# A change to a kernel

A Trainium2 kernel in Tile for eight cores. Each change is traced through the code before it is run; then its result is given, and at the end why.

## The inputs

From the reference program:

~~~python
D_MODEL = 2048
BATCH = 1
SEQ = 512
DEPTH = 1
N_MIXERS = 4
D_FF = 4 * D_MODEL
EPS = 1e-6
NEG = -1e30
FORCE = 1e30
CONV_WIDTH = 31
NSA_HEADS = 16
NSA_HEAD_DIM = D_MODEL // NSA_HEADS
NSA_KV_GROUPS = 4
NSA_HPG = NSA_HEADS // NSA_KV_GROUPS
CMP_BLOCK = 32
CMP_STRIDE = 16
SEL_BLOCK = 64
SEL_TOPK = 16
WINDOW = 512
NSA_Q_CHUNK = 32
POOL_WINDOWS = (2, 4, 8, 16)
POOL_GROUPS = len(POOL_WINDOWS)
POOL_GROUP_DIM = D_MODEL // POOL_GROUPS
MLA_HEADS = 16
MLA_NOPE_DIM = 128
MLA_ROPE_DIM = 64
MLA_V_DIM = 128
MLA_Q_RANK = 512
MLA_KV_RANK = 256
ROPE_THETA = 10000.0
MLA_Q_CHUNK = 128
N_USES = tuple((DEPTH - m + N_MIXERS - 1) // N_MIXERS for m in range(N_MIXERS))
kernel_name = "hybrid_conv_nsa_pool_mla_trunk"
~~~

The reference program's inputs, by name, type and shape, before any split over the cores:

~~~text
x: bfloat16 [1, 512, 2048]
c: bfloat16 [1, 2048]
ada_w: bfloat16 [1, 2048, 12288]
ada_b: bfloat16 [1, 12288]
norm1_g: bfloat16 [1, 2048]
norm2_g: bfloat16 [1, 2048]
mlp_w1: bfloat16 [1, 2048, 8192]
mlp_w2: bfloat16 [1, 8192, 2048]
final_g: bfloat16 [2048]
conv_w_in: bfloat16 [1, 2048, 4096]
conv_b_in: bfloat16 [1, 4096]
conv_w_dw: bfloat16 [1, 31, 2048]
conv_b_dw: bfloat16 [1, 2048]
conv_ln_g: bfloat16 [1, 2048]
conv_ln_b: bfloat16 [1, 2048]
conv_w_out: bfloat16 [1, 2048, 2048]
conv_b_out: bfloat16 [1, 2048]
nsa_w_q: bfloat16 [0, 2048, 2048]
nsa_w_kv_cmp: bfloat16 [0, 2048, 1024]
nsa_w_kv_slc: bfloat16 [0, 2048, 1024]
nsa_w_kv_win: bfloat16 [0, 2048, 1024]
nsa_cmp_pe: bfloat16 [0, 2, 32, 128]
nsa_cmp_w1: bfloat16 [0, 2, 32, 128, 128]
nsa_cmp_w2: bfloat16 [0, 2, 128, 128]
nsa_w_gate: bfloat16 [0, 2048, 48]
nsa_b_gate: bfloat16 [0, 48]
nsa_w_o: bfloat16 [0, 2048, 2048]
pool_w: bfloat16 [0, 4, 512, 512]
pool_b: bfloat16 [0, 2048]
pool_scale: bfloat16 [0, 2048]
mla_w_dq: bfloat16 [0, 2048, 512]
mla_q_norm_g: bfloat16 [0, 512]
mla_w_uq: bfloat16 [0, 512, 3072]
mla_w_dkv: bfloat16 [0, 2048, 320]
mla_kv_norm_g: bfloat16 [0, 256]
mla_w_uk: bfloat16 [0, 256, 2048]
mla_w_uv: bfloat16 [0, 256, 2048]
mla_w_o: bfloat16 [0, 2048, 2048]
~~~

## The kernel

This version passes the check below. Lines that stand in the diff are not repeated here, as marked.

~~~python
# ... lines 1 to 4 stand in the diff
CORES = ("core_a", "core_b", "hbm")
BF = mybir.dt.bfloat16
F32 = mybir.dt.float32
# ... lines 8 to 13 stand in the diff
EPS = 1e-6
XW = 32 + T + 4
def input_shard_spec():
    s = {}
    s["c"] = (None, CORES)
    s["ada_w"] = (None, CORES, None)
    s["norm2_g"] = (None, CORES)
    s["mlp_w1"] = (None, None, CORES)
    s["mlp_w2"] = (None, CORES, None)
    s["final_g"] = (CORES,)
    s["conv_w_dw"] = (None, None, CORES)
    s["conv_b_dw"] = (None, CORES)
    s["conv_ln_g"] = (None, CORES)
    s["conv_ln_b"] = (None, CORES)
    s["conv_w_out"] = (None, None, CORES)
# ... lines 29 to 35 stand in the diff
    for j in range(4):
        for m in range(8):
            k = 30 - 4 * m - j
            if k >= 0:
                t[k, 160 + j * 8 + m] = 0.5
    return t
def kernel(tc, ins, outs):
    nc = tc.nc
    out = outs[0]
    x = ins["x"][0]
    sp, act, pool, dve, pe = nc.sync, nc.scalar, nc.gpsimd, nc.vector, nc.tensor
    from contextlib import ExitStack
    es = ExitStack()
    with es:
        sb = es.enter_context(tc.sbuf_pool(name="sb", bufs=1))
# ... lines 51 to 57 stand in the diff
                    mybir.DependencyClass.Sync, mybir.DependencyReason.DATA), reason="order of the DMA queues")
        r_ada = sb.tile([128, 2, 8, 16], F32, name="r_ada")
        r_own = sb.tile([128, 8, 6], F32, name="r_own")
        r_g2 = sb.tile([128, 8, 2], F32, name="r_g2")
        r_ln = [sb.tile([128, 8, 4], F32, name=f"r_ln{c}") for c in range(NCH)]
        r_rms = [sb.tile([128, 8, 2], F32, name=f"r_rms{c}") for c in range(NCH)]
        r_vy = [sb.tile([128, 8, 2 * TC], BF, name=f"r_vy{c}") for c in range(NCH)]
        r_zf = [sb.tile([128, 8, 520], BF, name=f"r_zf{c}") for c in range(NCH)]
        shared = [r_ada[:], r_own[:], r_g2[:]] + [t[:] for g in (r_ln, r_rms, r_vy, r_zf) for t in g]
        cc = es.enter_context(tc.collective(replica_groups=[list(range(8))], shared_outs=shared, sems=25))
        sems = iter(cc.sems)
        def gather(dst, src):
            sem = next(sems)
            n = cc.remote_dma_broadcast_einops(dst, src, remote_sem=sem, repeat="R p f -> S p R f")
            cc.wait_inc(sem, n, acquire=[dst])
        def alltoall(dst, src):
            sem = next(sems)
            n = cc.remote_dma_broadcast_einops(dst, src, remote_sem=sem, rearrange="R p S f -> S p R f")
# ... lines 76 to 160 stand in the diff
            t = wk.tile([128, 16], F32, name="s_ada")
            done = dve.tensor_copy(t[:], pm[:])
            gather(r_ada[:, slot, :, :], t[:])
            return done
# ... lines 165 to 212 stand in the diff
            s1 = sb.tile([128, 16], BF, name="s1")
            dve.tensor_copy(s1[:], sh1[:])
            pc = pt.tile([128, 4], F32, name="pc", tag="sm")
            for h in range(2):
                for i in range(2):
                    for k in range(16):
                        pe.matmul(pc[:, 2 * h + i:2 * h + i + 1], win[:, k, h, i * 128:i * 128 + 128], s1[:, k:k + 1],
# ... lines 220 to 240 stand in the diff
            sq = wk.tile([128, 2, TC], BF, name="sq")
            for i in range(2):
                cp = pt.tile([128, TC], F32, name="cp", tag="tp")
                for m in range(8):
                    for g in range(4):
                        c0 = 32 + c * TC - 4 * m
# ... lines 247 to 254 stand in the diff
            for f, src in enumerate((u2s[c], sq)):
                for b in range(2):
                    for i in range(2):
                        pe.matmul(st[:, 2 * f + b:2 * f + b + 1], src[:, i, b * 128:(b + 1) * 128], ones[:],
                                  start=i == 0, stop=i == 1)
            ss = wk.tile([128, 4], F32, name="ss")
            dve.tensor_copy(ss[:], st[:])
            gather(r_ln[c][:], ss[:])
        def ln_rows(c):
            t = wk.tile([128, 4], F32, name="lnt")
            dve.tensor_reduce(t[:], r_ln[c][:].rearrange("p r f -> p f r"), axis=AX.X, op=OP.add)
            m2 = wk.tile([128, 2], F32, name="m2")
            dve.tensor_mul(m2[:], t[:, 0:2], t[:, 0:2])
            var = wk.tile([128, 2], F32, name="var")
            dve.scalar_tensor_tensor(var[:], t[:, 2:4], EPS, m2[:], OP.add, OP.subtract)
# ... lines 270 to 281 stand in the diff
                dve.tensor_mul(t1[:], u2s[c][:, i, :], bc[:, 0, :])
                t2 = wk.tile([128, TC], F32, name="t2", tag="t2")
                dve.tensor_sub(t2[:], t1[:], bc[:, 1, :])
                act.activation(vsend[c][:, i, :], t2[:], AF.Silu, bias=v2[:, 10 + i:11 + i], scale=v2[:, 8 + i:9 + i])
                gather(rv[:, :, i, :], vsend[c][:, i, :])
        own = sb.tile([128, 8], F32, name="own")
        a2 = sb.tile([128, 2], F32, name="a2")
        gb = sb.tile([128, 2], F32, name="gb")
        g2d = sb.tile([128, 2, 128], BF, name="g2d")
        zsend = [sb.tile([128, 2 * (TC + 1)], BF, name=f"zsend{c}") for c in range(NCH)]
        x1b = sb.tile([128, 2, T], BF, name="x1b")
        def own_mods(secs, dst):
# ... lines 294 to 300 stand in the diff
        def own_vectors():
            p2 = pt.tile([128, 64], BF, name="p2", tag="sm")
            pe.transpose(p2[:, 0:22], vec2[:], cst[0:22, 0:22])
            dve.tensor_copy(v2[:], p2[:, 0:22])
        def own_x():
            for i in range(2):
                pp = pt.tile([128, 4, 128], BF, name="ppo", tag="tp")
                for q in range(4):
                    pe.transpose(pp[:, q, :], xo[:, q, i * 128:(i + 1) * 128], ident)
                act.copy(xoT[:, i, :], pp[:].rearrange("p q t -> p (q t)"))
        def own_mods_use():
            o = own[:, 0:6]
            dve.tensor_reduce(o, r_own[:].rearrange("p r f -> p f r"), axis=AX.X, op=OP.add)
            dve.tensor_add(o, o, v2[:, 14:20])
            dve.scalar_tensor_tensor(a2[:], own[:, 4:6], 1.0, v2[:, 0:2], OP.add, OP.mult)
            dve.tensor_mul(gb[:], own[:, 0:2], v2[:, 12:14])
            for i in range(2):
                dve.tensor_copy(zsend[0][:, i * (TC + 1) + TC:i * (TC + 1) + TC + 1], own[:, 2 + i:3 + i])
                dve.tensor_scalar_add(xoT[:, i, :], xoT[:, i, :], gb[:, i:i + 1])
        def g2_use():
            o = own[:, 6:8]
            dve.tensor_reduce(o, r_g2[:].rearrange("p r f -> p f r"), axis=AX.X, op=OP.add)
            dve.tensor_add(o, o, v2[:, 20:22])
            for i in range(2):
                dve.tensor_scalar_mul(g2d[:, i, :], ident, own[:, 6 + i:7 + i])
        def w_out(c):
            W = TC + 1 if c == 0 else TC
# ... lines 328 to 346 stand in the diff
                for i in range(2):
                    pe.matmul(st[:, b:b + 1], sq[:, i, b * 128:(b + 1) * 128], ones[:], start=i == 0, stop=i == 1)
            ss = wk.tile([128, 2], F32, name="ss2")
            dve.tensor_copy(ss[:], st[:])
            gather(r_rms[c][:], ss[:])
        def rms_rows(c):
            t = wk.tile([128, 2], F32, name="rmt")
            dve.tensor_reduce(t[:], r_rms[c][:].rearrange("p r f -> p f r"), axis=AX.X, op=OP.add)
# ... lines 355 to 367 stand in the diff
                dve.tensor_mul(t1[:], acc[:, 0:TC], rb[:])
# ... lines 369 to 391 stand in the diff
            c, o = t0 // TC, t0 % TC
            return r_vy[c][:, :, 2 * o:2 * o + 2 * n]
        def f_view(q):
            t0, n = GR[q]
            c, b = t0 // TC, (t0 % TC) // 128
            return r_zf[c][:, :, b * 258:b * 258 + 258 * (n // 128)]
        ysend = {}
        w2 = []
        def mlp2(q, part):
            t0, n = GR[q]
            if part == 0:
                ysend[q] = sb.tile([128, 8, 2, n], BF, name=f"ysend{q}", tag=("X", "win", "ys2")[q])
            i = part
            for s in range(8):
                d = 2 * s + i
                acc = ps.tile([128, n], F32, name="acc2", tag="mm")
                for k in range(8):
                    pe.matmul(acc[:], w2[d // 8][:, k, (d % 8) * 128:(d % 8) * 128 + 128], hidb[:, k, t0:t0 + n],
                              start=k == 0, stop=k == 7)
                (dve.tensor_copy if s % 2 else act.copy)(ysend[q][:, s, i, :], acc[:])
            alltoall(y_view(q)[:, :, i * n:i * n + n], ysend[q][:, :, i, :])
        U16 = mybir.dt.uint16
        def reduce_out(q):
            t0, n = GR[q]
            nb = n // 128
            fs = wk.tile([128, 2, 258], BF, name="fs")
            yv = y_view(q).rearrange("p r (i t) -> p r i t", i=2)
            for b in range(nb):
                acc = ps.tile([128, 256], F32, name="accf", tag="mm")
                for i in range(2):
                    o = acc[:, i * 128:(i + 1) * 128]
                    pe.matmul(o, x1b[:, i, t0 + b * 128:t0 + b * 128 + 128], ident, start=True, stop=False)
                    for r in range(8):
                        pe.matmul(o, yv[:, r, i, b * 128:b * 128 + 128], g2d[:, i, :], start=False, stop=r == 7)
                junk = wk.tile([128, 256], BF, name="junk2")
                act.activation(junk[:], acc[:], AF.Square, accum_out=fs[:, b, 256:258].bitcast(F32))
                dve.tensor_mul(fs[:, b, 0:256], acc[:], fg[:])
            gather(f_view(q).bitcast(U16), fs[:, 0:nb, :].rearrange("p b f -> p (b f)").bitcast(U16))
        def store(q):
            t0, n = GR[q]
            for b in range(n // 128):
                v = f_view(q)[:, :, b * 258:b * 258 + 258]
                t = wk.tile([128, 1], F32, name="fst")
                stat = v[:, :, 256:258].bitcast(F32)
                dve.tensor_reduce(t[:], stat.rearrange("p r o -> p (o r)"), axis=AX.X, op=OP.add)
                dve.tensor_scalar(t[:], t[:], 1.0 / 2048, EPS, OP.mult, OP.add)
                rf = wk.tile([128, 1], F32, name="rf")
                pool.tensor_tensor(rf[:], t[:], mhalf[:, 0:1], OP.pow)
# ... lines 440 to 499 stand in the diff
        mlp2(1, 0)
        reduce_out(0)
        mlp2(1, 1)
        store(0)
        mlp2(2, 0)
        reduce_out(1)
        mlp2(2, 1)
        store(1)
        reduce_out(2)
        store(2)
~~~

## The check

Each version is built for the chip and then run in the instruction-level simulator with its race detector on. The run must end, and the outputs must be finite and agree with the reference within bounds. A version can fail by a data race, a semaphore race, a deadlock, NaN or inf, wrong values, a read of memory that it has not written, or a refusal by the build. The simulator fills memory that was never written with NaN and refuses most reads of bytes that still belong to an earlier tile. Tile gives a tile its slot at its first write; tiles of one tag take their slots in the order in which the code first writes them, while other ready work may be reordered; a deadlock over slots is found when the kernel is built.

## Change 1, to the kernel above

~~~diff
--- before.py
+++ after.py
@@ -1,4 +1,5 @@
 import numpy as np
+from ml_dtypes import bfloat16 as BF_NP
 import concourse.bass as bass
 import concourse.tile as tile
 from concourse import mybir
@@ -8,6 +9,7 @@
 AF = mybir.ActivationFunctionType
 OP = mybir.AluOpType
 AX = mybir.AxisListType
+E = mybir.EngineType
 T = 512
 TC = 256
 NCH = T // TC
@@ -29,7 +31,7 @@
     s["conv_b_out"] = (None, CORES)
     return s
 def _table():
-    t = np.zeros((128, 192), np.float32)
+    t = np.zeros((128, 192), BF_NP)
     t[:, :128] = np.eye(128)
     for p in range(128):
         t[p, 128 + p % 32] = 1.0
@@ -51,7 +53,7 @@
         wk = es.enter_context(tc.sbuf_pool(name="wk", bufs=2))
         ps = es.enter_context(tc.psum_pool(name="ps", bufs=4))
         pt = es.enter_context(tc.psum_pool(name="pt", bufs=2))
-        es.enter_context(tc.manual_schedule(engines={mybir.EngineType.PE, mybir.EngineType.Pool, mybir.EngineType.SP}))
+        es.enter_context(tc.manual_schedule(engines={E.PE, E.Pool, E.SP, E.DVE, E.Activation}))
         def after(later, *earlier):
             for e in earlier:
                 tc.add_manual_dep(later.ins, e.ins.name, mybir.DependencyInfo(
@@ -76,85 +78,71 @@
             cc.wait_inc(sem, n, acquire=[dst])
         xall = sb.tile([128, 4, 2048], BF, name="xall", tag="bigA")
         xt = [xall[:, t, :] for t in range(4)]
-        sp.dma_start(xt[0], x[0:128, :])
-        sp.dma_start(xt[1], x[128:256, :])
         ada = ins["ada_w"][0].rearrange("(k p) n -> p k n", p=128)
         adas = {}
-        def load_ada(sec):
+        pend = []
+        def load(dst, src, gate=None, depth=3):
+            ld = sp.dma_start(dst, src)
+            if gate is not None:
+                after(ld, gate)
+            if depth and len(pend) >= depth:
+                after(ld, pend[-depth])
+            pend.append(ld)
+            return ld
+        def load_x(t, **kw):
+            load(xt[t], x[t * 128:(t + 1) * 128, :], **kw)
+        def load_ada(sec, **kw):
             t = sb.tile([128, 2, 2048], BF, name=f"ada{sec}", tag="ada", bufs=3)
             adas[sec] = t
-            return [sp.dma_start(t[:, k, :], ada[:, k, sec * 2048:(sec + 1) * 2048]) for k in range(2)]
-        load_ada(1)
-        act.preload_act_table(AF.Silu)
+            for k in range(2):
+                load(t[:, k, :], ada[:, k, sec * 2048:(sec + 1) * 2048], **kw)
+        win = sb.tile([128, 16, 2, 256], BF, name="win", tag="win")
+        win_d = ins["conv_w_in"][0].rearrange("(k p) (h n) -> p k h n", p=128, h=2)
+        def load_win(k0, k1, **kw):
+            for h in range(2):
+                load(win[:, k0:k1, h, :], win_d[:, k0:k1, h, bass.ds(pid * 256, 256)], **kw)
         tab = nc.inline_tensor(_table(), name="tab")
         cst = sb.tile([128, 192], BF, name="cst")
-        pool.dma_start(cst[:], tab[:, :])
-        idf = sb.tile([128, 128], F32, name="idf")
-        pool.dma_start(idf[:], tab[:, 0:128])
         ident = cst[:, 0:128]
-        vec1 = sb.tile([50, 128], BF, name="vec1")
-        act.dma_start(vec1[0:2, :], ins["c"][0].rearrange("(k p) -> k p", p=128))
-        act.dma_start(vec1[2:18, :], ins["norm1_g"][0].rearrange("(k p) -> k p", p=128))
-        act.dma_start(vec1[18:50, :], ins["ada_b"][0, 0:4096].rearrange("(k p) -> k p", p=128))
+        vecc = sb.tile([2, 128], BF, name="vecc")
+        vec1 = sb.tile([48, 128], BF, name="vec1")
         wd = sb.tile([31, 256], BF, name="wd")
-        act.dma_start(wd[:], ins["conv_w_dw"][0])
+        vec2 = sb.tile([22, 128], BF, name="vec2")
+        row2 = lambda a: a.rearrange("(i p) -> i p", p=128)
+        act.dma_start(cst[:], tab[:, :])
+        act.dma_start(vecc[:], row2(ins["c"][0]))
+        act.preload_act_table(AF.Silu)
+        load_ada(1, depth=0)
+        load_x(0, depth=0)
+        pool.dma_start(vec1[0:16, :], ins["norm1_g"][0].rearrange("(k p) -> k p", p=128))
+        pool.dma_start(vec1[16:48, :], ins["ada_b"][0, 0:4096].rearrange("(k p) -> k p", p=128))
+        pool.dma_start(wd[:], ins["conv_w_dw"][0])
+        pool.dma_start(vec2[0:2, :], row2(ins["norm2_g"][0]))
+        pool.dma_start(vec2[6:8, :], row2(ins["conv_b_dw"][0]))
+        pool.dma_start(vec2[8:10, :], row2(ins["conv_ln_g"][0]))
+        pool.dma_start(vec2[10:12, :], row2(ins["conv_ln_b"][0]))
+        pool.dma_start(vec2[12:14, :], row2(ins["conv_b_out"][0]))
         pid = sp.partition_id()
-        win = sb.tile([128, 16, 2, 256], BF, name="win", tag="win")
-        win_d = ins["conv_w_in"][0].rearrange("(k p) (h n) -> p k h n", p=128, h=2)
-        def load_win(q):
-            for h in range(2):
-                sp.dma_start(win[:, 4 * q:4 * q + 4, h, :],
-                             win_d[:, 4 * q:4 * q + 4, h, bass.ds(pid * 256, 256)])
-        load_win(0)
-        load_win(1)
+        load_win(0, 2, depth=0)
         ones = sb.tile([128, 1], BF, name="ones")
         dve.memset(ones[:], 1.0 / 2048)
         mhalf = sb.tile([128, 4], F32, name="mhalf")
         dve.memset(mhalf[:], -0.5)
         X = sb.tile([128, 8, XW], BF, name="X", tag="X")
         dve.memset(X[:, :, 0:40], 0.0)
-        p1 = pt.tile([128, 64], BF, name="p1", tag="sm")
-        pe.transpose(p1[:, 0:50], vec1[:], cst[0:50, 0:50])
-        v1 = sb.tile([128, 50], F32, name="v1")
-        dve.tensor_copy(v1[:], p1[:, 0:50])
+        pc_ = pt.tile([128, 2], BF, name="pc_", tag="sm")
+        pe.transpose(pc_[:], vecc[:], cst[0:2, 0:2])
         cs = sb.tile([128, 2], BF, name="cs")
-        act.activation(cs[:], v1[:, 0:2], AF.Silu)
-        pw = pt.tile([128, 64], F32, name="pw", tag="sm")
-        for j in range(4):
-            for g in range(8):
-                pe.matmul(pw[32 * j:32 * j + 32, 8 * g:8 * g + 8], wd[:, 32 * g:32 * g + 32],
-                          cst[0:31, 160 + 8 * j:168 + 8 * j], start=True, stop=True)
-        wt = sb.tile([128, 64], F32, name="wt")
-        dve.tensor_copy(wt[:], pw[:])
-        wc = sb.tile([128, 64, 32], BF, name="wc")
-        ssq = sb.tile([128, 4, 2], F32, name="ssq")
-        rs1 = sb.tile([128, 4], F32, name="rs1")
-        hT = sb.tile([128, 16, T], BF, name="hT", tag="bigB")
-        xoT = sb.tile([128, 2, T], F32, name="xoT")
-        def norm_x(t):
-            junk = wk.tile([128, 2, 1024], BF, name="junk", tag="o")
-            act.activation(junk[:, 0, :], xt[t][:, 0:1024], AF.Square, accum_out=ssq[:, t, 0:1])
-            dve.scalar_tensor_tensor(junk[:, 1, :], xt[t][:, 1024:2048], 1.0, xt[t][:, 1024:2048], OP.mult, OP.mult,
-                                     accum_out=ssq[:, t, 1:2])
-            ms = wk.tile([128, 1], F32, name="ms")
-            dve.tensor_add(ms[:], ssq[:, t, 0:1], ssq[:, t, 1:2])
-            dve.tensor_scalar(ms[:], ms[:], 1.0 / 2048, EPS, OP.mult, OP.add)
-            pool.tensor_tensor(rs1[:, t:t + 1], ms[:], mhalf[:, 0:1], OP.pow)
-            dve.tensor_scalar_mul(xt[t], xt[t], rs1[:, t:t + 1])
-        def transpose_x(t):
-            for g in range(2):
-                pp = pt.tile([128, 8, 128], BF, name="pp", tag="tp")
-                for k in range(8):
-                    pe.transpose(pp[:, k, :], xt[t][:, (8 * g + k) * 128:(8 * g + k + 1) * 128], ident)
-                (dve.tensor_copy if g else act.copy)(hT[:, 8 * g:8 * g + 8, t * 128:(t + 1) * 128], pp[:])
-        norm_x(0)
-        norm_x(1)
-        transpose_x(0)
-        def ada_cols(dst, sec):
-            for b in range(16):
-                for k in range(2):
+        act.activation(cs[:], pc_[:], AF.Silu)
+        p1 = pt.tile([128, 48], BF, name="p1", tag="sm")
+        pe.transpose(p1[:], vec1[:], cst[0:48, 0:48])
+        v1 = sb.tile([128, 48], F32, name="v1")
+        dve.tensor_copy(v1[:], p1[:])
+        def ada_cols(dst, sec, first=True):
+            for k in range(2):
+                for b in range(16):
                     pe.matmul(dst[:, b:b + 1], adas[sec][:, k, b * 128:(b + 1) * 128], cs[:, k:k + 1],
-                              start=k == 0, stop=k == 1)
+                              start=first and k == 0 and b == 0, stop=k == 1, skip_group_check=True)
         def mod_gather(slot, sec):
             pm = pt.tile([128, 16], F32, name="pm1", tag="sm")
             ada_cols(pm[:], sec)
@@ -165,48 +153,89 @@
         def mod_sum(slot, sec):
             m = sb.tile([128, 16], F32, name=f"mod{sec}")
             dve.tensor_reduce(m[:], r_ada[:, slot, :, :].rearrange("p r f -> p f r"), axis=AX.X, op=OP.add)
-            dve.tensor_add(m[:], m[:], v1[:, 18 + 16 * sec:34 + 16 * sec])
+            dve.tensor_add(m[:], m[:], v1[:, 16 + 16 * sec:32 + 16 * sec])
             return m
         sent = mod_gather(0, 1)
-        transpose_x(1)
-        sc1 = mod_sum(0, 1)
+        load_win(2, 4, gate=sent, depth=0)
+        load_x(1, depth=0)
+        load_win(4, 8, depth=0)
+        load_win(8, 12, depth=5)
+        load_win(12, 16, depth=5)
+        load_ada(0, depth=4)
+        load_x(2)
+        ssq = sb.tile([128, 4], F32, name="ssq")
+        rs1 = sb.tile([128, 4], F32, name="rs1")
+        rsb = sb.tile([128, T], F32, name="rsb")
+        hT = sb.tile([128, 16, T], BF, name="hT", tag="bigB")
+        xoT = sb.tile([128, 2, T], F32, name="xoT")
         a1 = sb.tile([128, 16], F32, name="a1")
-        dve.scalar_tensor_tensor(a1[:], sc1[:], 1.0, v1[:, 2:18], OP.add, OP.mult)
-        after(sp.dma_start(xt[2], x[256:384, :]), sent)
-        sp.dma_start(xt[3], x[384:512, :])
-        load_win(2)
-        load_win(3)
-        load_ada(0)
+        def square_x(t):
+            junk = wk.tile([128, 2048], BF, name="junk", tag="o")
+            act.activation(junk[:], xt[t], AF.Square, accum_out=ssq[:, t:t + 1])
+        def scale_t(dst, pp, k0, n):
+            dve.tensor_tensor(dst, pp, a1[:, k0:k0 + n].unsqueeze(2).broadcast_to([128, n, 128]), OP.mult)
+        def transpose_x(t, pieces=1, between=None):
+            pps = []
+            for g in range(2):
+                pp = pt.tile([128, 8, 128], BF, name="pp", tag="tp")
+                for k in range(8):
+                    pe.transpose(pp[:, k, :], xt[t][:, (8 * g + k) * 128:(8 * g + k + 1) * 128], ident)
+                pps.append(pp)
+            if between:
+                between()
+            for g in range(2):
+                n = 8 // pieces if g == 0 else 8
+                for k in range(0, 8, n):
+                    scale_t(hT[:, 8 * g + k:8 * g + k + n, t * 128:(t + 1) * 128], pps[g][:, k:k + n, :], 8 * g + k, n)
+        def start_scale():
+            sc1 = mod_sum(0, 1)
+            dve.scalar_tensor_tensor(a1[:], sc1[:], 1.0, v1[:, 0:16], OP.add, OP.mult)
+        def row_scale(c):
+            ms = wk.tile([128, 2], F32, name="ms")
+            dve.tensor_scalar(ms[:], ssq[:, 2 * c:2 * c + 2], 1.0 / 2048, EPS, OP.mult, OP.add)
+            pool.tensor_tensor(rs1[:, 2 * c:2 * c + 2], ms[:], mhalf[:, 0:2], OP.pow)
+            h = halves(rs1[:, 2 * c:2 * c + 2], 2)
+            bc = pt.tile([128, TC], F32, name="bcr", tag="sm")
+            for b in range(2):
+                bcast(bc[:, b * 128:(b + 1) * 128], h, b)
+            act.copy(rsb[:, c * TC:(c + 1) * TC], bc[:])
+        def halves(col, n):
+            h = wk.tile([128, 2, 4], BF, name="hl")
+            dve.tensor_copy(h[:, 0, 0:n], col)
+            dve.tensor_sub(h[:, 1, 0:n], col, h[:, 0, 0:n])
+            return h
+        def bcast(dst, h, b):
+            for q in range(2):
+                pe.matmul(dst, h[:, q, b:b + 1].broadcast_to([128, 128]), ident, start=q == 0, stop=q == 1)
+        wc = sb.tile([128, 64, 32], BF, name="wc")
+        def conv_weights():
+            pw = pt.tile([128, 64], F32, name="pw", tag="sm")
+            for j in range(4):
+                for g in range(8):
+                    pe.matmul(pw[32 * j:32 * j + 32, 8 * g:8 * g + 8], wd[:, 32 * g:32 * g + 32],
+                              cst[0:31, 160 + 8 * j:168 + 8 * j], start=True, stop=True)
+            wt = sb.tile([128, 64], F32, name="wt")
+            dve.tensor_copy(wt[:], pw[:])
+            dve.tensor_tensor(wc[:], cst[:, 128:160].unsqueeze(1).broadcast_to([128, 64, 32]),
+                              wt[:].unsqueeze(2).broadcast_to([128, 64, 32]), OP.mult)
         xo = sb.tile([128, 4, 256], BF, name="xo")
-        sp.dma_start(xo[:], x.rearrange("(t p) d -> p t d", p=128)[:, :, bass.ds(pid * 256, 256)])
-        vec2 = sb.tile([22, 128], BF, name="vec2")
-        row2 = lambda a: a.rearrange("(i p) -> i p", p=128)
-        act.dma_start(vec2[0:2, :], row2(ins["norm2_g"][0]))
-        sp.dma_start(vec2[2:6, :], ins["conv_b_in"][0].rearrange("(h n) -> h n", h=2)[:, bass.ds(pid * 256, 256)]
-                     .rearrange("h (i p) -> h i p", p=128))
-        act.dma_start(vec2[6:8, :], row2(ins["conv_b_dw"][0]))
-        act.dma_start(vec2[8:10, :], row2(ins["conv_ln_g"][0]))
-        act.dma_start(vec2[10:12, :], row2(ins["conv_ln_b"][0]))
-        act.dma_start(vec2[12:14, :], row2(ins["conv_b_out"][0]))
-        sp.dma_start(vec2[14:22, :], ins["ada_b"][0, 4096:].rearrange("(s n) -> s n", s=4)[:, bass.ds(pid * 256, 256)]
-                     .rearrange("s (i p) -> s i p", p=128))
         fg = sb.tile([128, 256], BF, name="fg")
         wout = sb.tile([128, 16, 256], BF, name="wout", tag="wout")
         w1 = sb.tile([128, 16, 1024], BF, name="w1")
         w1_d = ins["mlp_w1"][0].rearrange("(k p) n -> p k n", p=128)
         def load_w1(half):
-            return [sp.dma_start(w1[:, 4 * q:4 * q + 4, half * 512:half * 512 + 512],
-                                 w1_d[:, 4 * q:4 * q + 4, half * 512:half * 512 + 512]) for q in range(4)]
+            for q in range(8):
+                load(w1[:, 2 * q:2 * q + 2, half * 512:half * 512 + 512],
+                     w1_d[:, 2 * q:2 * q + 2, half * 512:half * 512 + 512])
         def w_in_acc():
             return [ps.tile([128, 2, TC], F32, name="acc", tag="mm") for _ in range(2)]
-        def w_in(c, acc, ks):
+        def w_in(c, acc, ks, b0, b1):
             for k in ks:
-                v = hT[:, k, c * TC:(c + 1) * TC]
-                dve.tensor_scalar_mul(v, v, a1[:, k:k + 1])
+                v = hT[:, k, c * TC + b0 * 128:c * TC + b1 * 128]
                 for i in range(2):
                     for h in range(2):
-                        pe.matmul(acc[i][:, h, :], win[:, k, h, i * 128:i * 128 + 128], v,
-                                  start=k == 0 and h == 0, stop=k == 15, skip_group_check=True)
+                        pe.matmul(acc[i][:, h, b0 * 128:b1 * 128], win[:, k, h, i * 128:i * 128 + 128], v,
+                                  start=k == 0 and h == 0 and b0 == 0, stop=k == 15, skip_group_check=True)
         v2 = sb.tile([128, 22], F32, name="v2")
         bin_ = sb.tile([128, 4], F32, name="bin_")
         def c0_bias(sh1):
@@ -220,21 +249,28 @@
                                   start=k == 0, stop=k == 15)
             dve.tensor_add(bin_[:], pc[:], v2[:, 2:6])
             dve.tensor_scalar_mul(bin_[:, 2:4], bin_[:, 2:4], 0.5)
-        def glu(c, acc):
+        def glu_rows(c, acc):
+            r = rsb[:, c * TC:(c + 1) * TC]
+            gs, vs = [], []
+            for i in range(2):
+                g = wk.tile([128, TC], F32, name="gg", tag="x1")
+                dve.tensor_mul(g[:], acc[i][:, 1, :], r)
+                gs.append(g)
+                v = wk.tile([128, TC], F32, name="gv", tag="rb")
+                dve.tensor_mul(v[:], acc[i][:, 0, :], r)
+                vs.append(v)
+            return gs, vs
+        def glu(c, gs, vs):
             u = wk.tile([128, 2, TC], BF, name="u")
             for i in range(2):
-                th = wk.tile([128, TC], F32, name="th", tag="t1")
-                act.activation(th[:], acc[i][:, 1, :], AF.Tanh, bias=bin_[:, 2 + i:3 + i], scale=0.5)
-                tmp = wk.tile([128, TC], F32, name="glu", tag="t2")
-                dve.scalar_tensor_tensor(tmp[:], acc[i][:, 0, :], bin_[:, i:i + 1], th[:], OP.add, OP.mult)
-                dve.scalar_tensor_tensor(u[:, i, :], acc[i][:, 0, :], bin_[:, i:i + 1], tmp[:], OP.add, OP.add)
+                act.activation(gs[i][:], gs[i][:], AF.Tanh, bias=bin_[:, 2 + i:3 + i], scale=0.5)
+                act.activation(vs[i][:], vs[i][:], AF.Identity, bias=bin_[:, i:i + 1])
+                dve.scalar_tensor_tensor(u[:, i, :], gs[i][:], 1.0, vs[i][:], OP.add, OP.mult)
             for g in range(4):
                 for j in range(4):
                     c0 = 32 + c * TC + j
                     (act.copy if j == 3 else dve.tensor_copy)(X[32 * j:32 * j + 32, g::4, c0:c0 + TC],
                                                               u[32 * g:32 * g + 32, :, :])
-        def bcast(dst, col):
-            pe.matmul(dst, col.broadcast_to([128, 128]), idf[:], start=True, stop=True)
         vsend = [sb.tile([128, 2, TC], BF, name=f"vsend{c}") for c in range(NCH)]
         u2s = [sb.tile([128, 2, TC], BF, name=f"u2_{c}") for c in range(NCH)]
         def conv(c):
@@ -247,8 +283,8 @@
                         pe.matmul(cp[32 * g:32 * g + 32, :], wc[:, (4 * i + g) * 8 + m, :],
                                   X[:, 4 * i + g, c0:c0 + TC], start=m == 0, stop=m == 7,
                                   tile_position=(0, 32 * g))
+                act.activation(sq[:, i, :], cp[:], AF.Square, bias=v2[:, 6 + i:7 + i])
                 dve.tensor_scalar_add(u2s[c][:, i, :], cp[:], v2[:, 6 + i:7 + i])
-                act.activation(sq[:, i, :], cp[:], AF.Square, bias=v2[:, 6 + i:7 + i])
             return sq
         def ln_stats(c, sq):
             st = pt.tile([128, 4], F32, name="st", tag="sm")
@@ -270,12 +306,12 @@
             rm = wk.tile([128, 4], F32, name="rm")
             pool.tensor_tensor(rm[:, 0:2], var[:], mhalf[:, 0:2], OP.pow)
             dve.tensor_mul(rm[:, 2:4], rm[:, 0:2], t[:, 0:2])
-            return rm
+            return halves(rm[:], 4)
         def ln_silu(c, rm):
             bc = pt.tile([128, 2, TC], F32, name="bc", tag="tp")
             for f in range(2):
                 for b in range(2):
-                    bcast(bc[:, f, b * 128:(b + 1) * 128], rm[:, 2 * f + b:2 * f + b + 1])
+                    bcast(bc[:, f, b * 128:(b + 1) * 128], rm, 2 * f + b)
             rv = r_vy[c][:].rearrange("p r (i t) -> p r i t", i=2)
             for i in range(2):
                 t1 = wk.tile([128, TC], F32, name="t1", tag="t1")
@@ -294,7 +330,7 @@
             n = len(secs)
             pm = pt.tile([128, n, 16], F32, name="pm2", tag="sm")
             for q, s in enumerate(secs):
-                ada_cols(pm[:, q, :], s)
+                ada_cols(pm[:, q, :], s, q == 0)
             t = sb.tile([128, 8, n, 2], F32, name=f"s_own{n}")
             dve.tensor_copy(t[:], pm[:].rearrange("p s (r i) -> p r s i", i=2))
             alltoall(dst[:], t[:].rearrange("p r s i -> p r (s i)"))
@@ -328,19 +364,20 @@
             sq = wk.tile([128, 2, TC], BF, name="sq")
             rv = r_vy[c][:].rearrange("p r (i t) -> p r i t", i=2)
             accs = [ps.tile([128, TC], F32, name="acco", tag="mm") for _ in range(2)]
-            for i in range(2):
-                for kk in range(2):
+            for kk in range(2):
+                for i in range(2):
                     for r in range(8):
                         pe.matmul(accs[i][:], wout[:, 2 * r + kk, i * 128:(i + 1) * 128], rv[:, r, kk, :],
                                   start=kk + r == 0, stop=kk == 1 and r == 7)
-                x1 = wk.tile([128, TC], F32, name="x1")
+            for i in range(2):
+                x1 = wk.tile([128, TC], F32, name="x1", tag="x1")
                 dve.scalar_tensor_tensor(x1[:], accs[i][:], own[:, i:i + 1], xoT[:, i, c * TC:(c + 1) * TC],
                                          OP.mult, OP.add)
-                done = dve.tensor_scalar_mul(zsend[c][:, i * W:i * W + TC], x1[:], a2[:, i:i + 1])
+                dve.tensor_scalar_mul(zsend[c][:, i * W:i * W + TC], x1[:], a2[:, i:i + 1])
+                gather(r_zf[c][:, :, i * W:i * W + W], zsend[c][:, i * W:i * W + W])
                 act.activation(sq[:, i, :], x1[:], AF.Square)
                 act.copy(x1b[:, i, c * TC:(c + 1) * TC], x1[:])
-                gather(r_zf[c][:, :, i * W:i * W + W], zsend[c][:, i * W:i * W + W])
-            return sq, done
+            return sq
         def rms_stats(c, sq):
             st = pt.tile([128, 2], F32, name="st2", tag="sm")
             for b in range(2):
@@ -355,13 +392,28 @@
             dve.tensor_scalar_add(t[:], t[:], EPS)
             rm = wk.tile([128, 2], F32, name="rm2")
             pool.tensor_tensor(rm[:], t[:], mhalf[:, 0:2], OP.pow)
-            return rm
+            return halves(rm[:], 2)
         c1 = sb.tile([128, 8], F32, name="c1")
         hidb = sb.tile([128, 8, T], BF, name="hid", tag="wout")
-        def mlp1(c, rm):
+        late = []
+        def mlp1(c, ms):
             W = TC + 1 if c == 0 else TC
-            rb = wk.tile([128, TC], F32, name="rb")
-            def evict(m, acc):
+            for m in ms:
+                acc = ps.tile([128, 512], F32, name="acc1", tag="mm")
+                for i in range(2):
+                    for r in range(8):
+                        pe.matmul(acc[:, 0:W], w1[:, 2 * r + i, m * 128:(m + 1) * 128],
+                                  r_zf[c][:, r, i * W:i * W + W], start=i + r == 0, stop=i == 1 and r == 7)
+                late.append((c, m, acc))
+        def mlp1_rows(c, rm):
+            rb = wk.tile([128, TC], F32, name="rb", tag="rb")
+            bc = pt.tile([128, TC], F32, name="bc2", tag="tp")
+            for b in range(2):
+                bcast(bc[:, b * 128:(b + 1) * 128], rm, b)
+            act.copy(rb[:], bc[:])
+            return rb
+        def mlp1_evict(rb):
+            for c, m, acc in late:
                 if c == 0:
                     dve.tensor_copy(c1[:, m:m + 1], acc[:, TC:TC + 1])
                 t1 = wk.tile([128, TC], F32, name="t1", tag="t1")
@@ -369,23 +421,7 @@
                 t2 = wk.tile([128, TC], F32, name="t2", tag="t2")
                 act.activation(t2[:], t1[:], AF.Relu, bias=c1[:, m:m + 1])
                 act.activation(hidb[:, m, c * TC:(c + 1) * TC], t2[:], AF.Square)
-            late = []
-            for m in range(8):
-                acc = ps.tile([128, 512], F32, name="acc1", tag="mm")
-                for i in range(2):
-                    for r in range(8):
-                        pe.matmul(acc[:, 0:W], w1[:, 2 * r + i, m * 128:(m + 1) * 128],
-                                  r_zf[c][:, r, i * W:i * W + W], start=i + r == 0, stop=i == 1 and r == 7)
-                late.append((m, acc))
-                if m == 1:
-                    bc = pt.tile([128, TC], F32, name="bc2", tag="tp")
-                    for b in range(2):
-                        bcast(bc[:, b * 128:(b + 1) * 128], rm[:, b:b + 1])
-                    act.copy(rb[:], bc[:])
-                if m >= 1:
-                    for l in late:
-                        evict(*l)
-                    late = []
+            late.clear()
         GR = [(0, 256), (256, 128), (384, 128)]
         def y_view(q):
             t0, n = GR[q]
@@ -440,60 +476,85 @@
                 o = wk.tile([128, 8, 256], BF, name="o", tag="o")
                 dve.tensor_scalar_mul(o[:], v[:, :, 0:256], rf[:])
                 sp.dma_start(out[0, t0 + b * 128:t0 + b * 128 + 128, :], o[:].rearrange("p r f -> p (r f)"))
+        pp0 = transpose_x(0, 2, start_scale)
+        square_x(0)
         acc0 = w_in_acc()
-        w_in(0, acc0, range(0, 8))
-        dve.tensor_tensor(wc[:], cst[:, 128:160].unsqueeze(1).broadcast_to([128, 64, 32]),
-                          wt[:].unsqueeze(2).broadcast_to([128, 64, 32]), OP.mult)
-        norm_x(2)
-        norm_x(3)
-        w_in(0, acc0, range(8, 12))
+        w_in(0, acc0, range(0, 4), 0, 1)
+        conv_weights()
+        square_x(1)
+        transpose_x(1)
+        w_in(0, acc0, range(0, 4), 1, 2)
+        row_scale(0)
+        w_in(0, acc0, range(4, 12), 0, 2)
+        load_x(3)
+        load(xo[:], x.rearrange("(t p) d -> p t d", p=128)[:, :, bass.ds(pid * 256, 256)])
+        sp.dma_start(vec2[2:6, :], ins["conv_b_in"][0].rearrange("(h n) -> h n", h=2)[:, bass.ds(pid * 256, 256)]
+                     .rearrange("h (i p) -> h i p", p=128))
+        sp.dma_start(vec2[14:22, :], ins["ada_b"][0, 4096:].rearrange("(s n) -> s n", s=4)[:, bass.ds(pid * 256, 256)]
+                     .rearrange("s (i p) -> s i p", p=128))
+        for q in range(4):
+            load(wout[:, 4 * q:4 * q + 4, :], ins["conv_w_out"][0].rearrange("(k p) n -> p k n", p=128)[:, 4 * q:4 * q + 4, :])
+        load_ada(2)
+        load_ada(3)
+        w_in(0, acc0, range(12, 16), 0, 2)
+        mod_gather(1, 0)
+        pool.dma_start(fg[:], ins["final_g"][:].partition_broadcast(128))
+        load_ada(4)
+        gv0 = glu_rows(0, acc0)
         transpose_x(2)
-        w_in(0, acc0, range(12, 16))
-        transpose_x(3)
+        square_x(2)
         own_vectors()
-        acc1 = w_in_acc()
-        w_in(1, acc1, range(0, 4))
-        sent = mod_gather(1, 0)
-        after(sp.dma_start(wout[:], ins["conv_w_out"][0].rearrange("(k p) n -> p k n", p=128)), sent)
-        load_ada(2)
-        w_in(1, acc1, range(4, 9))
         sh1 = mod_sum(1, 0)
         c0_bias(sh1)
-        glu(0, acc0)
-        load_ada(3)
-        load_ada(4)
-        pool.dma_start(fg[:], ins["final_g"][:].partition_broadcast(128))
-        w_in(1, acc1, range(9, 16))
+        acc1 = w_in_acc()
+        w_in(1, acc1, range(0, 16), 0, 1)
+        glu(0, *gv0)
+        transpose_x(3)
+        square_x(3)
+        sq0 = conv(0)
+        w_in(1, acc1, range(0, 8), 1, 2)
+        ln_stats(0, sq0)
+        row_scale(1)
+        w_in(1, acc1, range(8, 16), 1, 2)
+        load_w1(0)
+        gv1 = glu_rows(1, acc1)
+        rm0 = ln_rows(0)
+        ln_silu(0, rm0)
+        glu(1, *gv1)
         own_x()
-        sq0 = conv(0)
-        glu(1, acc1)
-        load_w1(0)
-        ln_stats(0, sq0)
         own_mods([2, 3, 4], r_own)
-        rm0 = ln_rows(0)
+        sq1 = conv(1)
         own_mods_use()
-        sq1 = conv(1)
-        ln_silu(0, rm0)
+        load_w1(1)
+        sqa = w_out(0)
         ln_stats(1, sq1)
         rm1 = ln_rows(1)
         ln_silu(1, rm1)
-        sqa, zdone = w_out(0)
         rms_stats(0, sqa)
-        rma = rms_rows(0)
-        after(load_w1(1)[0], zdone)
         load_ada(5)
         w2_d = ins["mlp_w2"][0].rearrange("(k p) n -> p k n", p=128)
         for q in range(2):
             t = sb.tile([128, 8, 1024], BF, name=f"w2_{q}", tag="bigB" if q else "bigA")
-            for kk in range(4):
-                sp.dma_start(t[:, 2 * kk:2 * kk + 2, :], w2_d[:, 2 * kk:2 * kk + 2, q * 1024:(q + 1) * 1024])
+            for kk in range(8):
+                load(t[:, kk:kk + 1, :], w2_d[:, kk:kk + 1, q * 1024:(q + 1) * 1024])
             w2.append(t)
-        sqb, _ = w_out(1)
+        mlp1(0, [0, 1])
+        rma = rms_rows(0)
+        sqb = w_out(1)
+        rba = mlp1_rows(0, rma)
+        mlp1_evict(rba)
+        mlp1(0, [2])
         rms_stats(1, sqb)
-        mlp1(0, rma)
+        mlp1_evict(rba)
+        for m in range(3, 8):
+            mlp1(0, [m])
+            mlp1_evict(rba)
         rmb = rms_rows(1)
-        mlp1(1, rmb)
+        rbb = mlp1_rows(1, rmb)
         own_mods([5], r_g2)
+        for m in range(8):
+            mlp1(1, [m])
+            mlp1_evict(rbb)
         g2_use()
         mlp2(0, 0)
         mlp2(0, 1)
~~~

### Trace

1. Hunks in order.
 - Imports `BF_NP`; adds `E`; `_table` becomes bf16.
 - `manual_schedule` gains DVE and Activation.
 - Loads go through `load` and its `pend` list. `idf` is dropped, `vec1` is cut to 48 rows, and `vecc` is new.
 - `ada_cols` is k-outer with one start.
 - `mod_sum` offsets move. `norm_x` is replaced by `square_x`, `row_scale`, `rsb`; `transpose_x` scales by `a1`.
 - `halves`/`bcast` become bf16 pairs.
 - `w_in` gains `b0, b1`. `glu` splits into `glu_rows` (tags `x1`, `rb`) and `glu`.
 - `conv` swaps its two reads of `cp`. `w_out` is kk-outer. `mlp1` splits into `mlp1`, `mlp1_rows`, `mlp1_evict`.
 - The main order is rewritten.

2. Constants. `act.dma_start(cst[:], tab[:, :])` copies bf16 to bf16. The Trainium skill's DMA page allows casts only from GpSimd, so this needed the new table dtype, and it has it. 0, 0.5 and 1 are exact. The only printed user of `idf` was the old `bcast`, now rewritten on `ident`.

3. Vectors. `vec1` holds `norm1_g` in rows 0..15 and `ada_b` in 16..47. `mod_sum` reads `16 + 16 * sec`: 16..31 for sec 0, 32..47 for sec 1. `a1` uses `v1[:, 0:16]`. `vecc` is written before its transpose into `pc_[128, 2]`. `vec2` rows 0:2, 6:8, 8:10, 10:12, 12:14 come from Pool and 2:6, 14:22 from SP, all before `own_vectors()`. All 22 rows are covered.

4. SP queue. `pend` is [ada1 k0, ada1 k1, x0, win, win] after the first loads. Each `pend[-depth]` is taken before the append, so it names an earlier DMA on the same queue. `load_win(2, 4, gate=sent)` waits for a DVE copy needing only ada 1, `cs` and PE, all loaded earlier. `pid` is set before the first `load_win`. No backward edge arises.

5. `ada` slots (3): ada1, ada0, ada2, then ada3 on ada1's, ada4 on ada0's, ada5 on ada2's. `load_ada(4)` follows `mod_gather(1, 0)`, the last reader of ada0. `load_ada(5)` follows `own_mods([2, 3, 4], ...)`.

6. Does one start spoil the sums in `ada_cols`? At k=0, b=0 the start clears the bank. At k=0, b=1..15 the bits are clear, so each column is overwritten. At k=1 they are set and add. In `own_mods`, q=1 and 2 pass `first=False` and use other columns (48 fp32, one bank). This is the skill's PSUM idiom: start only on the first matmul, disjoint columns.

7. `w_in`, chunk 0. `range(0, 4), 0, 1`: k=0, h=0 clears each `acc[i]` bank; h=1 overwrites; k=1..3 add. `range(0, 4), 1, 2`: no start, columns 128..255 of each h still clear, so k=0 overwrites. k=4..15 over 256 columns add. Chunk 1 runs all 16 k for block 0, then block 1 onto clear bits; `stop` has no effect on bits. Sums are complete.

8. Arithmetic. `hT` now holds x·a1, unnormalised. `rsb` columns are rstd per token: `bcast` gives out[m, n] = h[n] through `ident`, hi then lo, with start on q=0. A start for b=1 clears bits of the already finished b=0, harmless. `glu_rows` multiplies both halves by `r`, and then the bias is added. Tanh takes 0.5·g plus `bin_[2:4]`, already halved by `c0_bias`. u = (tanh+1)·v equals the old v·tanh + v. `ssq` is taken from unmodified `xt`. The pair keeps about 16 bits of rstd.

9. Operands. `scale_t` reads one PSUM input (`pp`, bf16) and one SBUF broadcast. `glu_rows` likewise has one PSUM input. Pool's pow reads `ms` and `mhalf`, both SBUF. The transposes write 2 and 48 bf16 columns at unit step, so the skill's pair-write rule is met.

10. Does program order on every engine close a cycle over PSUM slots?
 - `mm` (4): acc0 s0,s1; acc1 s2,s3; w_out(0) s0,s1; mlp1(0,[0,1]) s2,s3, held in `late`; w_out(1) s0,s1, freed by its own evictions. `mlp1_evict(rba)` then frees s2,s3 before `mlp1(0, [2])`. acc0 is drained by `glu_rows(0, acc0)` before acc1 is written.
 - `tp` (2): both `pp` of a transpose are read before the next user; `start_scale` between them takes none.
 - `sm` (2): every tile is evicted in its own helper.
 Banks: 4+2+2 = 8.

11. SBUF slots. `x1` and `rb`: gv0 is consumed by `glu(0, ...)` before `glu_rows(1, ...)`, gv1 before `w_out(0)`; `rba` and `rbb` take one slot each. `sq`: sq0, sq1, sqa; sqa needs sq0, read by `ln_stats(0, sq0)` earlier; sqb needs sq1, read by `ln_stats(1, sq1)` earlier. `hl`: every pair is used before two further pairs are made. `hidb` shares tag `wout`; its first write is in the first `mlp1_evict`, after `w_out(1)`, the last reader. Evicting before `w_out(1)` would only have made Activation wait for its reads of `wout`. `w2` lands on `xall` and `hT` after `square_x(3)` and the last `w_in`.

12. Space, bytes per partition. Receive buffers 34688; xall, ada, win 57344; small inputs 1664; X 8768; ones to rs1 352; rsb 2048; hT 16384; xoT 4096; a1, wc, wt 4416; xo, fg, wout 10752; w1 32768; v2, bin_, s1 160; vsend, u2s 4096; own, a2, gb, g2d 608; zsend, x1b 4160; s_own, mod, c1 416; ys2 4096. Sum 186816. `wk` twice: 11808 large (o 4096, t1, t2, x1, rb, sq, u 6144, junk2 512, fs 1056) and 448 small, 24512. Total 211328 against about 212,800 (about 208 KiB by the skill's SBUF page). It fits by about 1,500; that page writes ≈208, so a thin margin remains.

13. Collectives. Semaphores used: 2 mod, 2 ln, 4 vy, 2 rms, 4 zf, 2 own, 6 y, 3 f = 25, the `sems=25` given. Can a remote y overwrite `r_vy[0]` while a peer's `w_out(0)` reads it? The sender's `mlp2(0, 0)` needs `hidb`, hence both zf gathers from that peer, each sent after its accumulators finished. Together they cover all its reads. f into `r_zf[c]` waits likewise on y, hence on the peer's mlp1. All cores keep one order.

14. Remaining reads. `glu` on chunk 1 writes X from column 288; `conv(0)` reads below 288. `w_out(0)` follows `own_x` and `own_mods_use`, which write `xoT`, `own`, `a2` and column TC of `zsend[0]`. `c1` is written for each m in chunk 0 before chunk 1 reads it. The two `cp` reads are on different engines in one bank, and Tile serialises them.

15. Weighing. No fault was found. The riskiest new access is the pair of `mlp1(0, [0, 1])` accumulators kept across `w_out(1)`; it is closed by four `mm` slots and by `mlp1_evict(rba)` coming after `w_out(1)` and before `mlp1(0, [2])`. Residual doubt is the roughly 1.5 KiB of space. The forecast is a pass.

Verdict before the run: it passes the check (chance of passing: 83 in 100).

### Result

The version passed the check.

## Why change 1 passed

A near version deadlocked:

~~~text
concourse.bass_interp.DeadlockException: Deadlock detected!
Tile ada5_1228 (needed by I-1229, InstDMACopy from kernel.py::85) is waiting for a slot of tag 'ada' of pool 'sb' (bufs=3); all of that tag's slots are held by ada2_409, ada3_412, ada4_469.
Tile t1_885 (needed by I-886, InstTensorTensor from kernel.py::318) is waiting for a slot of tag 't1' (without tag= or offset=, a tile's tag is its name) of pool 'wk' (bufs=2); all of that tag's slots are held by gg_856, gg_860.
Tile ppo_928 (needed by I-929, InstMatmult from kernel.py::345) is waiting for a slot of tag 'tp' of pool 'pt' (bufs=2); all of that tag's slots are held by bc_876, ppo_922.
[cut]
~~~

From that version to this one:

~~~diff
--- before.py
+++ after.py
@@ -254,8 +254,8 @@
             gs, vs = [], []
             for i in range(2):
-                g = wk.tile([128, TC], F32, name="gg", tag="t1")
+                g = wk.tile([128, TC], F32, name="gg", tag="x1")
                 dve.tensor_mul(g[:], acc[i][:, 1, :], r)
                 gs.append(g)
-                v = wk.tile([128, TC], F32, name="gv", tag="t2")
+                v = wk.tile([128, TC], F32, name="gv", tag="rb")
                 dve.tensor_mul(v[:], acc[i][:, 0, :], r)
                 vs.append(v)
@@ -371,5 +371,5 @@
                                   start=kk + r == 0, stop=kk == 1 and r == 7)
             for i in range(2):
-                x1 = wk.tile([128, TC], F32, name="x1")
+                x1 = wk.tile([128, TC], F32, name="x1", tag="x1")
                 dve.scalar_tensor_tensor(x1[:], accs[i][:], own[:, i:i + 1], xoT[:, i, c * TC:(c + 1) * TC],
                                          OP.mult, OP.add)
@@ -407,5 +407,5 @@
                 late.append((c, m, acc))
         def mlp1_rows(c, rm):
-            rb = wk.tile([128, TC], F32, name="rb")
+            rb = wk.tile([128, TC], F32, name="rb", tag="rb")
             bc = pt.tile([128, TC], F32, name="bc2", tag="tp")
             for b in range(2):
~~~

The riskiest place is the stretch where `gs` and `vs` stay live. `gv1 = glu_rows(1, acc1)` fills both slots of its two `wk` tags, and `glu(1, *gv1)` reads them only after `ln_silu(0, rm0)`. `ln_silu` itself allocates `tag="t1"` and `tag="t2"`.

DVE now follows program order. With `tag="t1"` on `gg`, the first `t1` write in `ln_silu` precedes, on the same engine, the `glu` reads that would free a slot. The near version shows this: `t1_885` waits while `gg_856` and `gg_860` hold both slots. They are chunk 1's pair: tiles of one tag are first written in code order, so chunk 0's pair, freed by `glu(0, *gv0)`, had left both slots before the tiles written just ahead of `ln_silu`'s `t1` took them.

The other two waits follow from it. `bc_876` stays held for `ln_silu`, and `ppo_922` for an `act.copy` that stands behind `ln_silu`'s activations, so `ppo_928` from `own_x` finds no `tp` slot. PE then never reaches `own_mods([2, 3, 4], r_own)`, which would free a slot for `ada5_1228`.

Here `gg` has `tag="x1"` and `gv` has `tag="rb"`. The next takers, `w_out(0)` and `mlp1_rows`, both come after `glu(1, *gv1)`. The deciding rule comes from the message and the code: a full tag whose release lies later in the same engine's fixed order never frees.

On a chip. No chip run of this version is shown, and a pass in the simulator leaves that open.

The trace in hindsight. The deciding step was 11, with "gv1 before `w_out(0)`". It placed the release ahead of the next `x1` user but never named `ln_silu(0, rm0)`, the taker of `t1` and `t2` inside the live range; step 15 ranked the `mlp1(0, [0, 1])` accumulators as riskier.

Step 4 is false in "needing only ada 1, `cs` and PE": DVE order also puts the copy of `p1` into `v1` first, which needs `vec1` from two Pool DMAs. No cycle follows. Step 10's "every tile is evicted in its own helper" is loose: `pc_` and `p1` belong to no helper, but each is evicted next to its own transpose, so the conclusion stands.

Recounted, 186816 + 24512 = 211328 bytes, about 1,500 below about 212,800, and the collectives use 25 semaphores. The run settles the doubt over space in the build.

To carry over. When a change keeps `wk` tiles live across another helper and also fixes an engine's order, list every tag that helper allocates before the release. No tag that those live tiles fill may appear there where their release lies later in the same engine's fixed order.
